# A change to a kernel

A Trainium2 kernel in raw Bass. Each change is traced through the code before it is run; then its result is given, and at the end why.

## The inputs

From the reference program:

~~~python
D_MODEL = 1024
BATCH = 1
SEQ = 512
DEPTH = 1
HY_WIDTH = 512
HY_GROUPS = 8
HY_ORDER = 2
HY_EMB = 33
HY_BANDS = (HY_EMB - 1) // 2
HY_FILT_HIDDEN = 64
HY_FAST_DECAY = 0.3
HY_SLOW_DECAY = 1.5
HY_DECAY_TARGET = 1e-2
HY_MAX_DECAY = math.log(HY_DECAY_TARGET) / HY_FAST_DECAY
HY_MIN_DECAY = math.log(HY_DECAY_TARGET) / HY_SLOW_DECAY
HY_COLS = 3 * HY_WIDTH
RW_WIDTH = 512
RW_HEAD = 64
RW_HEADS = RW_WIDTH // RW_HEAD
RW_LORA_W = 64
RW_LORA_A = 64
RW_LORA_G = 128
RW_GN_EPS = 64e-5
RW_SIZES = [RW_WIDTH, RW_WIDTH, RW_WIDTH, RW_LORA_W, RW_LORA_W, RW_LORA_A, RW_LORA_A, RW_LORA_G]
RW_OFFSETS = [sum(RW_SIZES[:i + 1]) for i in range(len(RW_SIZES) - 1)]
RW_COLS = sum(RW_SIZES)
GATE_COLS = 2 * D_MODEL
IN_COLS = HY_COLS + RW_COLS + GATE_COLS
FFN_HIDDEN = ((8 * D_MODEL + 3 * 256 - 1) // (3 * 256)) * 256
DN_ALPHA = (2.0 * DEPTH) ** 0.25
DN_BETA = (8.0 * DEPTH) ** -0.25
LN_EPS = 1e-5
DEPTH_2 = 2
N_MIXERS = 2
MLA_HEADS = 8
MLA_Q_LORA = 256
MLA_V = 128
def setup_inputs(seed=0):
    out = dict(first_inputs(seed))
    for name, value in second_inputs(seed + 1).items():
        if name != "x":
            out[name + "_2"] = value
    return out
def setup_inputs(seed=0):
    import zlib
    import numpy as np
    out = dict(_drawn_inputs(seed))
    spreads = {}
    factors = {'hy_conv_b': 8.0,
     'hy_filt_b1': 5.184,
     'hy_filt_b2': 4.902,
     'hy_filt_b3': 3.768,
     'hy_sin_freq': 8.0,
     'rw_w2': 6.246,
     'rw_a0': 8.0,
     'rw_a2': 2.994,
     'rw_k_k': 8.0,
     'rw_k_a': 6.172,
     'rw_gn_w': 8.0,
     'rw_gn_b': 8.0,
     'ln1_b': 2.724,
     'ln2_b': 2.877,
     'mla_q_norm_2': 8.0,
     'mla_kv_norm_2': 8.0,
     'hgrn_lb_logits_2': 8.0,
     'hgrn_out_norm_2': 5.924}
    for name, (base, spread) in spreads.items():
        noise = np.random.default_rng([zlib.crc32(name.encode()), seed]).standard_normal(out[name].shape)
        drawn = base * np.exp(spread * noise) if base else spread * noise
        out[name] = __import__('jax').numpy.asarray(drawn.astype(out[name].dtype))
    for name, factor in factors.items():
        out[name] = (out[name] * factor).astype(out[name].dtype)
    return out
~~~

## The kernel

This version passes the check below. Parts that the changes do not touch are left out, as marked.

~~~python
import math
from contextlib import ExitStack
import numpy as np
import concourse.bass as bass
from concourse import mybir
ALU = mybir.AluOpType
ACT = mybir.ActivationFunctionType
F32 = mybir.dt.float32
F32R = mybir.dt.float32r
I32 = mybir.dt.int32
U32 = mybir.dt.uint32
P = 128
SEQ, D = 512, 1024
TT, DT = SEQ // P, D // P
HYW, RWW = 512, 512
HALF = SEQ // 2
HT = 4
FFN = 2816
FT = FFN // P
RC = 64
NRC = SEQ // RC
# ... lines 22 to 52 left out
def shape_constants():
# ... lines 54 to 71 left out
    back = np.stack([np.cos(th).T / L, -np.sin(th).T / L])
# ... lines 73 to 104 left out
def build(nc, t, c, out):
    with ExitStack() as ctx:
# ... lines 107 to 118 left out
        def wait(eng, s, value):
            if not (isinstance(value, int) and value <= 0):
                eng.wait_ge(s, value)
# ... lines 122 to 151 left out
        PS = ctx.enter_context(nc.psum_tensor("psum_banks", [P, 8, 512], F32))
# ... lines 153 to 181 left out
        x_turned, turned_hi, x_kept = sem("x_turned"), sem("x_turned_hi"), sem("x_by_channel")
# ... lines 183 to 227 left out
        def columns(bank, w, act_, kt=DT):
# ... lines 229 to 316 left out
        def stage_hyena(params):
# ... lines 318 to 445 left out
            def back(o, ch, odd, ft):
# ... lines 447 to 451 left out
            def pe(e):
                mm = nc.tensor.matmul
                for n in range(12):
# ... lines 455 to 463 left out
                    if n in (1, 3, 5):
# ... lines 465 to 470 left out
                        for h in range(2):
                            last = mm(PS[half_(h), 4, :], fw[64 * h:64 * h + k, 64 * layer:64 * layer + 64],
# ... lines 473 to 480 left out
                    if 7 <= n < 11:
# ... lines 482 to 488 left out
                        for k in range(TT):
                            h, first = k % 2, 2 * P * (k % 2) + k // 2
                            mm(PS[:, 4 + k, :], hid[half_(h), first:first + 2 * P - 1:2], fw4[half_(h), q, :], start=True,
# ... lines 492 to 510 left out
                for ch in range(HT):
                    if ch == HT // 2:
                        e.wait_ge(ahead_kept, 1)
                    for odd in range(2):
                        back(0, ch, odd, 0)
                e.wait_ge(y_spec, 2)
                for ch in range(HT + 2):
                    if ch < HT:
                        for odd in range(2):
                            last = back(0, ch, odd, 1)
# ... lines 521 to 530 left out
                for ft in range(2):
                    e.wait_ge(y_spec, 3 + ft)
                    e.wait_ge(spec_read, 6)
                    for ch in range(HT):
                        if ch == HT // 2:
                            e.wait_ge(ahead_kept, HELD)
                        for odd in range(2):
                            last = back(1, ch, odd, ft)
                        if ft:
                            last.then_inc(y_back, 1)
            def times(eng, step, out, z, h):
                re, im = (z[:, r:r + 1, :].broadcast_to([P, 2, HYW]) for r in range(2))
                step(eng.tensor_tensor(out, re, h, ALU.mult))
                step(eng.tensor_tensor(z, im, h[:, ::-1, :], ALU.mult))
                step(eng.tensor_tensor(out[:, 0, :], out[:, 0, :], z[:, 0, :], ALU.subtract))
                step(eng.tensor_tensor(out[:, 1, :], out[:, 1, :], z[:, 1, :], ALU.add))
            def dve(e):
# ... lines 548 to 550 left out
                for n in range(12):
                    e.wait_ge(hy_scaled, n + 1)
                    b = PS[:, n % 4, :]
                    link(v.scalar_tensor_tensor(vh[:, n, 1:SEQ], b[:, 0:SEQ - 1], col("hy_conv_w", n),
                                                vh[:, n, 1:SEQ], ALU.mult, ALU.add))
                    link(v.scalar_tensor_tensor(vh[:, n, 0:SEQ - 1], b[:, 1:SEQ], col("hy_conv_w", 24 + n),
                                                vh[:, n, 0:SEQ - 1], ALU.mult, ALU.add))
# ... lines 558 to 560 left out
                    if n in (1, 3, 5):
                        layer = n // 2
                        e.wait_ge(f_sum, layer + 1)
                        link(v.tensor_scalar(arg, PS[:, 4, :], col(f"hy_filt_b{layer + 1}"), col("hy_sin_freq", layer),
                                             ALU.add, ALU.mult))
# ... lines 566 to 573 left out
                    if n in (9, 11):
# ... lines 575 to 577 left out
                        link(v.tensor_tensor(sums[o], fwd, bwd, ALU.add))
                        link(v.tensor_tensor(sums[o][0:1, 0, :], sums[o][0:1, 0, :], skip_row[:, o, :], ALU.add))
# ... lines 580 to 582 left out
                for ft in range(2):
                    e.wait_ge(even_kept, ft + 1)
                    e.wait_ge(spec, spec_no(0, ft, 1))
                    v.tensor_tensor(Hp[0][:, ft], Eb[:, ft], odd_half(ft), ALU.add)
# ... lines 587 to 589 left out
                for o in range(2):
                    def fold(ft):
# ... lines 592 to 594 left out
                        link(v.tensor_tensor(Eb[:, ft], Eb[:, ft], odd_half(ft), ALU.add))
                        e.sem_inc(spec_read, 1)
                    def filtered(ft):
                        times(v, link, Z[:, ft, 0], Eb[:, ft], Hp[o][:, ft])
                        times(v, link, Z[:, ft, 1], Mb[:, ft], Hm[o][:, ft])
                        link(v.tensor_tensor(Yeven[o][:, ft], Z[:, ft, 0], Z[:, ft, 1], ALU.add))
# ... lines 601 to 620 left out
            def pool(e):
                g = nc.gpsimd
                step = Chain(e, pool_step)
# ... lines 624 to 627 left out
                for ft in range(2):
                    even, odd = H[:, 1, ft, 0], H[:, 1, ft, 1]
                    step(g.tensor_tensor(Hm[1][:, ft], even, odd, ALU.subtract))
                    step(g.tensor_tensor(even, even, odd, ALU.add))
# ... lines 632 to 635 left out
            parts.append(dict(sp=sp, act=act, pe=pe, dve=dve, pool=pool, chunks=base + 12, end=base + 14 + HELD, starts=True))
            return raw, (y_back, 2 * HT)
        dve_count, act_count, pool_count = [0], [0], [0]
        def reduce_angle(v, link, A, R):
            link(v.tensor_scalar(R, A, 1.0 / TWO_PI, ROUND, ALU.mult, ALU.add))
            link(v.tensor_scalar(R, R, ROUND, None, ALU.subtract))
            for part in (PI_HI, PI_MID, PI_LO):
                link(v.scalar_tensor_tensor(A, R, -part, A, ALU.mult, ALU.add))
            link(v.tensor_scalar(A, A, PI_CLAMP, -PI_CLAMP, ALU.min, ALU.max))
        def stage_rwkv(raw, x_read):
            DECAY = math.exp(-0.5)
            LV = 5
            tail = {}
            a = Area("rwkv", at=0, end=LATE)
            M5 = a(2, 2 * TT, 5, RC)
            LT, Mb, L2, Mk, Bt = (M5[:, :, :, n, :] for n in range(5))
            MbBt = M5[:, :, :, 1::3, :]
            X, T, Kt = a(2, 2 * TT, RC), a(2, 2 * TT, RC), a(2, TT, P)
# ... lines 654 to 660 left out
            Am = a(2, 2 * TT, RC)
            Vt, LTm = a(TT, P), a(2, 4, 4, RC)
            Z0At, U0Wt, St = a(2, 2, 2 * TT, RC), a(2, 2, 2 * TT, RC), a(2, 2 * TT, RC)
            Z0, At, U0, Wt = (z[:, :, n] for z in (Z0At, U0Wt) for n in range(2))
            Mi = Z0
            kraw, ksq, kk, yo, ysq = (a(SEQ) for _ in range(5))
            ends2, n8, v8, omka = a(2, 2, NRC), a(2 * TT), a(2 * TT), a(HT)
            b = Area("rwkv_table", at=0, end=TT * D, first=XTOK)
            w2, a2, masks, restart, first, levels = b(SEQ), b(SEQ), b(8, RC), b(SEQ), b(2, RC).bitcast(U32), b(2 * LV, RC)
            b.at = (TT - 1) * D
            id64, g2 = b(RC), b(SEQ)
# ... lines 672 to 678 left out
                "level_masked", "level_a", "level_a_kept", "inverse_step", "inverse_kept"))
            zu_done, zu_kept, w_kept = (sem(n) for n in ("z_and_uw_sums", "z_and_first_uw_kept", "second_uw_kept"))
            maps_done, maps_kept, r_kept = (sem(n) for n in (
                "state_and_read_maps", "state_maps_kept", "read_maps_kept"))
            s_done, s_kept, ya_done, ya_kept, yb_done = (sem(n) for n in (
                "state_sum", "state_kept", "rw_y_inner", "rw_y_inner_kept", "rw_y_state"))
# ... lines 685 to 691 stand in the diff
            order = [12, 13, 14] + [g * HT + ht for ht in range(HT) for g in range(3)]
            TURNED = (3, 4, 5, 0, 1, 2, 6)
            FRONT = [("f", k) for k in range(24)]
            BEGIN = (0, 3, 5, 9, 12, 15, 18, 20, 22, 24)
            BOTH = [("f", 0), ("f", 1)]
            for k in range(12):
# ... lines 698 to 701 left out
            hf_ = lambda n: slice(RC * n, RC * n + RC)
            def after(h, name):
                return len(POST) * h + POST.index(name) + 1
# ... lines 705 to 714 left out
            def other_half(h, p):
                return hf_(h if p else 1 - h)
# ... lines 717 to 719 left out
            def spread(m, n):
                return m.rearrange("p (o c) -> p o c", o=1).broadcast_to([P, n, RC])
            def steps_of(ht):
                ahead = ht + 1 < HT
                if not ahead:
                    return [step for k in range(12) for step in ((("p", k, ht - 1), ("y", k // 2, None)) if k % 2 and k < 11
                                                                  else (("p", k, ht - 1),))] + [("y", k, None) for k in (5, 6)]
                return [(kind, k, ht + 1 if kind == "f" else ht - 1) for kind, k in BOTH if kind == "f" or ht > 0]
            def beside(ht, n, front, post, early):
                todo = steps_of(ht)
                at = lambda m: -(-m * len(todo) // (4 * LV))
                for kind, k, h in todo[at(n):at(n + 1)]:
# ... lines 732 to 752 left out
            def act(e):
# ... lines 754 to 756 left out
                early = lambda k: tail["high"](e, k)
# ... lines 758 to 767 left out
                for ht in range(HT):
                    for n, (bank, dst) in enumerate(zip(TURNED, (Bt[:, 0], Kt[:, 0], At[:, 0], Bt[:, 1], Kt[:, 1], At[:, 1], Vt))):
                        e.wait_ge(turned, 7 * ht + n + 1)
                        wait(e, yb_done, ht)
# ... lines 772 to 800 left out
                    wait(e, y_step, after(ht - 1, "end"))
                    s.activation(yo.rearrange("p (t h c) -> p t h c", t=TT, h=2), by_ck(PS[:, 0:2, 0:256]),
                                 ACT.Copy).then_inc(ya_kept, 1)
                tail["x_high"](e, 0)
                post_act(e, HT - 1, 2)
                tail["x_high"](e, 1)
                post_act(e, HT - 1, 5)
                tail["x_high"](e, 2)
                post_act(e, HT - 1, 9)
                tail["x_high"](e, 3)
                tail["act_end"](e)
# ... lines 812 to 850 left out
            def post_act(e, ht, k):
                s = nc.scalar
                if k == 2:
                    e.wait_ge(y_step, after(ht, "center"))
                    s.activation(ysq, yo, ACT.Square).then_inc(y_step, 1)
                elif k == 5:
                    e.wait_ge(y_step, after(ht, "veps"))
                    s.activation(v8, v8, ACT.Sqrt).then_inc(y_step, 1)
                elif k == 9:
                    e.wait_ge(y_step, after(ht, "scaled"))
                    s.activation(yo, yo, ACT.Identity, scale=col("rw_gn_w", ht), bias=col("rw_gn_b", ht)).then_inc(y_step, 1)
            def wide(out, lhs, rhs):
                return nc.tensor.matmul(out, lhs, rhs, start=True, stop=True)
            def head_sums(out, z):
                for tt in range(TT):
                    last = nc.tensor.matmul(out[:, 2 * tt:2 * tt + 2], z[:, tt * P:(tt + 1) * P], half_ones[:, 0:P:RC],
                                            start=True, stop=True)
                return last
            def by_head(out, z):
                for tt in range(TT):
                    for h in range(2):
                        lhs = z[:, 2 * tt + h:2 * tt + h + 1].broadcast_to([P, RC])
                        last = nc.tensor.matmul(out[RC * h:RC * h + RC, tt * P:(tt + 1) * P], lhs,
                                                ident[:, :], start=True, stop=True)
                return last
            def front_pe(e, ht, k):
                cs = slice(ht * P, (ht + 1) * P)
                if k in (0, 3):
# ... lines 879 to 885 left out
                    for d in range(2):
                        r = slice(64 * d, 64 * d + 64)
# ... lines 888 to 900 left out
            def post_pe(e, ht, k):
                if k == 0:
                    e.wait_ge(y_step, after(ht, "sum"))
                    e.wait_ge(zu_kept, 3 * min(ht + 2, HT) - 1)
                    wide(HC, half_ones[:, :], yo).then_inc(y_step, 1)
                elif k == 2:
                    wide(HD, g2[:, ht * P:(ht + 1) * P], ur[14]).then_inc(gate_done, 1)
                elif k == 3:
                    e.wait_ge(y_step, after(ht, "square"))
                    head_sums(HC, ysq).then_inc(y_step, 1)
                elif k == 7:
                    e.wait_ge(y_step, after(ht, "rs"))
                    by_head(HC, v8).then_inc(y_step, 1)
            def pe(e):
                mm, tr = nc.tensor.matmul, nc.tensor.transpose
# ... lines 916 to 923 left out
                for ht in range(HT):
                    AR = AR2[:, ht % 2]
                    wait(e, ya_kept, ht)
# ... lines 927 to 933 left out
                    e.wait_ge(chan_ready, 2 * ht + 2)
                    for d in range(2):
                        for tt in range(TT):
                            tr(PS[:, 7, hf_(4 * d + tt)], AR[RC:P, d, tt, 0, :], ident[RC:P, RC:P])
                    for d in range(2):
                        turn(3 * d, Bc[:, d])
# ... lines 940 to 945 stand in the diff
                        last.then_inc(turned, 1)
                    wait(e, y_step, after(ht - 1, "sum"))
                    turn(6, ur[2 * HT + ht])
                    e.wait_ge(by_token, 7 * ht + 6)
                    for d in range(2):
                        for tt in range(TT):
# ... lines 952 to 957 left out
                            tiles = [(p, h, slice(64 * p, 64 * p + 64), slice(tt * P + RC * h, tt * P + RC * h + RC))
                                     for p in range(2) for h in range(2)]
                            for p, h, r, ts_ in tiles:
                                mm(PS[hf_(h), bk + p, 0:P], Bc[r, d, ts_], AR[r, d, tt, :, hf_(h)], start=True, stop=True)
                            for p, h, r, ts_ in tiles:
                                mm(PS[hf_(h), bk + p, P:2 * P], Kc[r, d, ts_], AR[r, d, tt, :, hf_(h)], start=True, stop=True)
                            for p, h, r, ts_ in tiles:
                                if p == 0:
                                    mm(PS[hf_(1 - h), bk, 320:384], Bc[r, d, ts_], AR[r, d, tt, 0, hf_(h)], start=True, stop=True)
                            for p, h, r, ts_ in tiles:
                                last = mm(PS[hf_(h), bk + p, 2 * P:2 * P + RC], AR[r, d, tt, 0, hf_(h)], Bc[r, d, ts_],
                                          start=True, stop=True)
                            last.then_inc(gram, 1)
                    def level_a(lev, d):
                        e.wait_ge(lm, 2 * step_of(ht, lev, d))
                        for tt in range(TT):
                            for p in range(2):
                                for h in range(2):
                                    last = mm(PS[other_half(h, p), 2 * d + p, hf_(tt)], LTm[hf_(h), (ht * LV + lev) % 2, 2 * d + p, tt, :],
                                              T[hf_(h), d, unit(tt, p), :], start=True, stop=True)
# ... lines 978 to 981 left out
                    for d in range(2):
                        for tt in range(TT):
                            for p in range(2):
                                for h in range(2):
                                    last = mm(PS[other_half(h, p), 4 + 2 * d + p, hf_(tt)], L2[hf_(h), d, unit(tt, p), :],
                                              Vt[hf_(h), tt, 64 * p:64 * p + 64], start=True, stop=True)
                        last.then_inc(zu_done, 1)
                    def inverse_step(d, p, tt, to, lhs, rhs):
                        for h in range(2):
                            b = other_half(h, p)
                            last = mm(PS[hf_(h) if to == "T" else b, 2 * d + (p if to == "T" else 1 - p),
                                         hf_(tt if to == "T" else TT + tt)],
# ... lines 994 to 1020 left out
                    for d in range(2):
                        e.wait_ge(inv_kept, step_of(ht, LV - 1, d))
                        e.wait_ge(zu_kept, 3 * ht + d + 1)
                        for tt in range(TT):
                            for p in range(2):
                                for h in range(2):
                                    b = other_half(h, p)
                                    last = mm(two(PS[hf_(h), 2 * d + p, :])[:, :, tt, :], X[b, d, unit(tt, p), :],
                                              Z0At[b, d, :, unit(tt, p), :], start=True, stop=True)
                        last.then_inc(zu_done, 1)
                    wait(e, y_step, after(ht - 1, "end"))
                    e.wait_ge(front_read, min(ht + 2, HT))
                    quads = [(p, h, slice(64 * p, 64 * p + 64)) for p in range(2) for h in range(2)]
                    for d in range(2):
# ... lines 1035 to 1038 left out
                        for tt in range(TT):
                            for p, h, r in quads:
                                last = mm(two(PS[r, 4 + 2 * d + h, :])[:, :, tt, :], Wt[hf_(h), d, unit(tt, p), :],
                                          MbBt[hf_(h), d, unit(tt, p), :, :], start=True, stop=True)
                        last.then_inc(maps_done, 1)
                        for tt in range(TT):
                            for p, h, r in quads:
                                mm(PS[r, 2 * d + h, tt * RC:(tt + 1) * RC], Kt[hf_(h), d, tt, r], Vt[hf_(h), tt, r], start=True,
                                   stop=False)
                            for p, h, r in quads:
                                last = mm(PS[r, 2 * d + h, tt * RC:(tt + 1) * RC], Bt[hf_(h), d, unit(tt, p), :],
                                          U0[hf_(h), d, unit(tt, p), :], start=False, stop=True)
                        last.then_inc(maps_done, 1)
                    def inner(tt):
                        for n in range(4):
                            d = n // 2
                            for p, h, r in quads:
                                lhs, rhs = ((U0[hf_(h), d, unit(tt, p), :], Mb) if n % 2 == 0 else (Vt[hf_(h), tt, r], Mk))
# ... lines 1057 to 1062 stand in the diff
                        if step == 1:
                            e.wait_ge(maps_kept, 4 * ht + 4)
                        else:
                            e.wait_ge(s_kept, (NRC - 2) * ht + step - 1)
                        for d in range(2):
                            ck, was = (NRC - 1 - step, NRC - step) if d else (step, step - 1)
                            for p in range(2):
                                r = slice(64 * p, 64 * p + 64)
                                last = mm(PS[r, 2 + d, 0:RC], Mi[r, d, ck, :],
                                          St[r, d, was, :], start=True, stop=True)
                        last.then_inc(s_done, 1)
                        if step == 5 and ht == HT - 1:
                            e.wait_ge(r_kept, 2 * HT)
                            post(ht, 2)
                        if step < TT:
# ... lines 1078 to 1093 stand in the diff
                post_pe(e, HT - 1, 3)
                tail["turn"](e, 2)
                post_pe(e, HT - 1, 7)
                tail["turn"](e, 3)
                tail["pe_end"](e)
            def front_dve(e, link, ht, k):
                v = nc.vector
                AR, ends = AR2[:, ht % 2], ends2[:, ht % 2]
                r_, k_, v_ = ur[ht], ur[HT + ht], ur[2 * HT + ht]
                tt_ = lambda z: z.rearrange("p (t c) -> p t c", t=TT)
                if k in (2, 5):
                    d = k // 5
                    rev = slice(None, None, -1) if d else slice(None)
                    e.wait_ge(sigs, 4 * ht + d + 1)
                    link(v.tensor_tensor_scan(G[:, d, rev], restart, sig[:, d, rev], 0.0, ALU.mult, ALU.add))
# ... lines 1109 to 1119 left out
                elif k == 10:
                    e.wait_ge(k_raw, 2 * ht + 2)
                    link(v.tensor_tensor(k_, Kc[:, 0, :], Kc[:, 1, :], ALU.add))
# ... lines 1123 to 1134 left out
                elif k >= 16:
                    d, n = divmod(k - 16, 4)
                    e.wait_ge(exps, 6 * ht + 3 * d + 3)
                    if n == 0:
                        v.tensor_tensor(AR[:, d, :, 0, :], tt_(kk), tt_(sig[:, d, :]), ALU.mult)
                    elif n == 1:
                        v.tensor_tensor(AR[:, d, :, 1, :], tt_(r_), tt_(E0[:, d, :]), ALU.mult)
                    elif n == 2:
                        v.tensor_tensor(Bc[:, d, :], Bc[:, d, :], G[:, d, :], ALU.mult)
                    else:
                        last_ = E0[:, d, :].rearrange("p (k c) -> p k c", c=RC)[:, :, 0 if d else RC - 1]
# ... lines 1146 to 1148 left out
            def post_dve(e, link, ht, k):
                v = nc.vector
                if k == 1:
                    e.wait_ge(y_step, after(ht, "mean"))
                    v.scalar_tensor_tensor(yo, HC, -1.0 / RC, yo, ALU.mult, ALU.add).then_inc(y_step, 1)
                elif k == 4:
                    e.wait_ge(y_step, after(ht, "var"))
                    v.tensor_scalar(v8, HC[:, 0:2 * TT], 1.0 / RC, GN_EPS, ALU.mult, ALU.add).then_inc(y_step, 1)
                elif k == 6:
                    e.wait_ge(y_step, after(ht, "sd"))
                    v.reciprocal(v8, v8).then_inc(y_step, 1)
                elif k == 8:
                    e.wait_ge(y_step, after(ht, "bc"))
                    v.tensor_tensor(yo, yo, HC, ALU.mult).then_inc(y_step, 1)
                elif k == 10:
                    e.wait_ge(y_step, after(ht, "affine"))
                    v.tensor_tensor(yo, yo, ur[HT + ht], ALU.add).then_inc(y_step, 1)
                elif k == 11:
                    e.wait_ge(gate_done, ht + 1)
                    e.wait_ge(y_step, after(ht, "bonus"))
                    v.tensor_tensor(yrT[:, ht, :], yo, HD, ALU.mult).then_inc(y_step, 1)
            def dve(e):
# ... lines 1171 to 1174 left out
                early = lambda k: tail["low"](e, k)
# ... lines 1176 to 1179 left out
                link(v.tensor_scalar(omka, col("rw_k_a", 0, HT), -1.0, 1.0, ALU.mult, ALU.add))
                for n, tile in enumerate(order):
                    e.wait_ge(rw_scaled, n + 1)
                    u, bank, factor = ur[tile], tile_sums(n), half_mu[:, tile:tile + 1]
                    link(v.scalar_tensor_tensor(u[:, 1:SEQ], bank[:, 0:SEQ - 1], factor, u[:, 1:SEQ], ALU.mult, ALU.add))
                    link(v.scalar_tensor_tensor(u[:, 0:SEQ - 1], bank[:, 1:SEQ], factor, u[:, 0:SEQ - 1], ALU.mult, ALU.add))
# ... lines 1186 to 1191 left out
                for ht in range(HT):
                    AR, ends = AR2[:, ht % 2], ends2[:, ht % 2]
                    wait(e, preset, 2 * ht)
                    for d in range(2):
# ... lines 1196 to 1198 left out
                        four = lambda m: m.rearrange("p (a b c) -> p a b c", a=1, b=1).broadcast_to([P, 2, 2, RC])
                        for tt in range(0, TT, 2):
                            n = (ht * 2 + d) * TT + tt
                            bk = 2 * (n % 4)
                            two, banks = slice(tt, tt + 2), PS[:, bk:bk + 4, :]
# ... lines 1204 to 1206 left out
                            v.copy_predicated(heads(T)[:, two], four(first[:, 1 - d, :]),
                                              banks[:, :, 2 * P:2 * P + RC].rearrange("p (t q) c -> p t q c", q=2))
                            at_x = banks.rearrange("p (t b) c -> p t (b c)", t=2)[:, :, 320:704].rearrange("p t (q c) -> p t q c", q=2)
                            v.copy_predicated(heads(X)[:, two], four(first[:, d, :]), at_x[:, :, :, 0:RC]).then_inc(gram_kept, 2)
                    for lev in range(LV):
# ... lines 1212 to 1214 left out
                        for d in range(2):
                            e.wait_ge(inv_done, step_of(ht, lev, d))
                            banks = PS[:, 2 * d:2 * d + 2, :]
                            if lev + 1 < LV:
                                ts_ = half(by_bank(T[:, d]), lev, d)
                                v.tensor_tensor(ts_, ts_, half(banks[:, :, 0:256], lev, d), ALU.add)
                            xs = half(by_bank(X[:, d]), lev, d, 1)
                            v.tensor_tensor(xs, xs, half(banks[:, ::-1, 256:512], lev, d, 1), ALU.add).then_inc(inv_kept, 1)
# ... lines 1223 to 1228 left out
                    for d in range(2):
                        e.wait_ge(maps_done, 4 * ht + 2 * d + 1)
                        one = id64.rearrange("p (a b c) -> p a b c", a=1, b=1).broadcast_to([P, TT, 2, RC])
                        v.tensor_tensor(chunks_(Mi[:, d]), one, by_ck(PS[:, 4 + 2 * d:6 + 2 * d, 256:512]), ALU.add).then_inc(maps_kept, 1)
                        e.wait_ge(maps_done, 4 * ht + 2 * d + 2)
                        fall = ends[:, d, :].rearrange("p (t h o) -> p t h o", t=TT, o=1).broadcast_to([P, TT, 2, RC])
                        v.tensor_tensor(chunks_(St[:, d]), by_ck(PS[:, 2 * d:2 * d + 2, 0:256]), fall, ALU.mult).then_inc(maps_kept, 1)
                    for step in range(1, NRC - 1):
                        e.wait_ge(s_done, (NRC - 2) * ht + step)
                        e.wait_ge(maps_kept, 4 * ht + 4)
                        for d in range(2):
                            ck = NRC - 1 - step if d else step
                            ins = v.scalar_tensor_tensor(St[:, d, ck, :], PS[:, 2 + d, 0:RC],
                                                         ends[:, d, ck:ck + 1], St[:, d, ck, :], ALU.mult, ALU.add)
                        ins.then_inc(s_kept, 1)
                        late(ht, *{1: (19,), 4: (20,), 5: (21,), 6: (22, 23)}.get(step, ()))
                        if step in (2, 3):
                            d = step - 2
                            rd = AR[:, d, :, 1, :].rearrange("p t (h c) -> p t h c", h=2)
# ... lines 1248 to 1254 stand in the diff
                post_dve(e, link, HT - 1, 6)
                tail["x_low"](e, 1)
                post_dve(e, link, HT - 1, 8)
                tail["x_low"](e, 2)
                post_dve(e, link, HT - 1, 10)
                post_dve(e, link, HT - 1, 11)
                tail["x_low"](e, 3)
                tail["dve_end"](e)
# ... lines 1263 to 1268 left out
                            if not lev:
                                e.wait_ge(gram_kept, 2 * TT * ht + TT * (q // 2 + 1))
                            wait(e, a_done, (n - 2) * 2 + q // 2 + 1)
                            nc.gpsimd.tensor_tensor(LTm[:, n % 2, q], LT[:, q // 2, TT * (q % 2):TT * (q % 2) + TT, :], spread(levels[:, 2 * lev + q // 2, :], 4),
                                                    ALU.mult).then_inc(lm, 1)
            parts.append(dict(sp=sp, act=act, pe=pe, dve=dve, pool=pool, chunks=base + 15))
            tail.update(x_may_come=(("channels", chan_ready, 2 * HT), ("masked", gram_kept, 2 * TT * HT), ("levels", lm, 4 * LV * HT),
                                    ("gate", gate_done, HT), ("maps", maps_kept, 4 * HT)),
                        maps_read=(r_kept, 2 * HT), inner_kept=(ya_kept, HT), y_done=lambda n: (y_step, after(n, "end")),
                        reads_done=(y_step, after(HT - 2, "sum")), at=kv_split)
            return tail
        def stage_mix(tail):
            at = tail["at"]
            S2 = HT * SEQ
            ys = [tuple(place(f"{n}_out_{part}", STAGE + at + where, [P, HT, SEQ], F32R)
                        for part, where in zip(("hi", "lo"), places))
                  for n, places in (("hyena", (0, S2)), ("rwkv", (2 * S2, 4 * S2)))]
            a = Area("mix", at=at + 5 * S2, end=LATE)
# ... lines 1287 to 1313 left out
            def load_x(e, tt, *after):
                for s, n in after:
                    e.wait_ge(s, n)
                e.dma_start(x[:, tt, :], t["x"][0, tt * P:(tt + 1) * P, :]).then_inc(x_last if tt == TT - 1 else x_in, 16)
            def sp(e):
                for m in range(SLOTS):
                    load(e, m)
                may = {n: (s, v) for n, s, v in tail["x_may_come"]}
# ... lines 1322 to 1333 left out
            def y_high(e, k):
# ... lines 1335 to 1337 left out
                elif m:
                    e.wait_ge(*tail["y_done"](j))
                    e.wait_ge(*tail["reads_done"])
                nc.scalar.activation(ys[m][0][:, j, :], (yhT, yrT)[m][:, j, :], ACT.Copy).then_inc(y_hi, 1)
            def y_low(e, k):
                m, j = divmod(k, HT)
                e.wait_ge(y_hi, k + 1)
                nc.vector.tensor_tensor(ys[m][1][:, j, :], (yhT, yrT)[m][:, j, :], ys[m][0][:, j, :].bitcast(F32),
                                        ALU.subtract).then_inc(y_lo, 1)
            def x_banks(tt):
                b = 0 if tt % 2 else 4
                return PS[:, b:b + 2, :].rearrange("p b (c s) -> p b c s", c=4)
            def turn(e, tt):
                if tt < TT - 1:
                    e.wait_ge(x_in, 16 * TT)
                else:
                    e.wait_ge(x_last, 32)
                if tt >= 2:
                    e.wait_ge(x_kept, DT + tt - 1)
                elif tt:
                    e.wait_ge(*tail["inner_kept"])
                else:
                    e.wait_ge(*tail["maps_read"])
                for ch in range(DT):
                    last = nc.tensor.transpose(x_banks(tt)[:, ch // 4, ch % 4, :], x[:, tt, ch * P:(ch + 1) * P], ident[:, :])
                last.then_inc(x_turned, 1)
            def x_high(e, tt):
                e.wait_ge(x_turned, DT + tt + 1)
                nc.scalar.activation(by_tile(xhi, tt), x_banks(tt), ACT.Copy).then_inc(turned_hi, 1)
            def x_low(e, tt):
                e.wait_ge(turned_hi, DT + tt + 1)
                nc.vector.tensor_tensor(by_tile(xlo, tt), x_banks(tt), by_tile(xhi, tt).bitcast(F32), ALU.subtract).then_inc(x_kept, 1)
# ... lines 1370 to 1406 left out
            tail.update(high=y_high, low=y_low, x_high=x_high, x_low=x_low, turn=turn, act_end=act_end, pe_end=pe_end,
                        dve_end=lambda e: y_low(e, 2 * HT - 1))
            chan_free, chan_all = tail["x_may_come"][0][1:]
# ... lines 1410 to 1445 left out
            def dve(e):
                v = nc.vector
                for n in range(DT):
# ... lines 1449 to 1455 left out
                    v.tensor_tensor(mx[:, h, :], t1[:, h, :], t2[:, h, :], ALU.add).then_inc(sums, 1)
# ... lines 1457 to 1469 left out
        def held_rows(wdram, kt, held, seam=None):
# ... lines 1471 to 1481 left out
            def slot_of(k):
                if seam and SPLITS <= k < body:
                    rows_ = slice(2 * (k - SPLITS), 2 * (k - SPLITS) + 2)
# ... lines 1485 to 1506 left out
            def tile(e, aT, k, tt):
                wh, wl = slot_of(k)
                e.wait_ge(lo_done, base + k + 1)
                for h in range(2):
                    cs, ts_ = slice(h * 512, (h + 1) * 512), slice(tt * P, (tt + 1) * P)
# ... lines 1512 to 1531 left out
        def stage_norm(wdram, aT, kt, alpha, gsrc, bsrc, x_waits=None, starts=None, seam=None):
# ... lines 1533 to 1535 left out
            stats, mv, sd = a(TT, 12), a(TT, 2), a(TT)
# ... lines 1537 to 1543 left out
            after = base + kt
            ahead = {}
            def ahead_slot(q):
                if q < SPLITS:
                    return tuple(z[:, q, :] for z in held)
                return whi[:, (after + q) % SPLITS, :], wlo[:, (after + q) % SPLITS, :]
            def ahead_high(e, q):
                n = after + q
                e.wait_ge(weights_in[n % SLOTS], 16 * (n // SLOTS + 1))
                e.wait_ge(chunks_done, after - TAIL + 1 + q)
                nc.scalar.activation(ahead_slot(q)[0], ring[:, n % SLOTS, :], ACT.Copy).then_inc(hi_done, 1)
            def ahead_low(g):
                for q in range(SPLITS):
                    n = after + q
# ... lines 1558 to 1560 left out
            def ahead_split(e, q):
                e.wait_ge(lo_done, after + q + 1)
# ... lines 1563 to 1579 left out
            def deviation(e, tt):
                e.wait_ge(var_ready, t0 + tt + 1)
                nc.scalar.activation(sd[:, tt:tt + 1], mv[:, tt, 1:2], ACT.Sqrt).then_inc(sd_ready, 1)
# ... lines 1583 to 1608 left out
            def dve(e):
# ... lines 1610 to 1618 left out
                for tt in range(TT):
                    if tt < TT - 1:
                        e.wait_ge(summed, (TT - 1) * n0 + tt + 1)
                    else:
                        e.wait_ge(chunks_done, after)
# ... lines 1624 to 1629 left out
                    v.tensor_scalar(mv[:, tt, 1:2], mv[:, tt, 1:2], LN_EPS, None, ALU.add).then_inc(var_ready, 1)
# ... lines 1631 to 1635 left out
                    v.scalar_tensor_tensor(xt, y, sd[:, tt:tt + 1], halves(gb[:, 1, :]), ALU.mult, ALU.add).then_inc(normed, 1)
# ... lines 1637 to 1745 left out
        def stage_mla(ahead):
            PB = 4
# ... lines 1748 to 1778 left out
            mx, rs = a(PB), a(PB)
# ... lines 1780 to 1908 left out
            def latent_high(e, pair, tiles):
                e.wait_ge(lat_step, lat(pair, "scaled"))
# ... lines 1911 to 1920 left out
            def exponential(e, n):
# ... lines 1922 to 1924 left out
                nc.scalar.activation(Pm[:, n % PB, 0:N], PS[:, n % 4, 0:N], ACT.Exp, bias=mx[:, n % PB:n % PB + 1],
                                     accum_out=rs[:, n % PB:n % PB + 1]).then_inc(sc_exp, 1)
# ... lines 1927 to 2059 left out
            def dve(e):
# ... lines 2061 to 2073 left out
                def turn_part(j):
# ... lines 2075 to 2078 left out
                    v.tensor_tensor(rot[j], rot[j], R, ALU.add).then_inc(rot_step, 1)
# ... lines 2080 to 2282 left out
        def stage_hgrn():
# ... lines 2284 to 2299 left out
            eG, ms, rs = a(TT), a(TT), a(TT)
# ... lines 2301 to 2409 left out
            def act_slot(e, h, lev):
# ... lines 2411 to 2430 left out
                if lev == 2:
                    if h:
                        e.wait_ge(out_step, upto(OUT, h - 1, "var"))
                        s.activation(rs, rs, ACT.Ln).then_inc(out_step, 1)
                        e.wait_ge(out_step, upto(OUT, h - 1, "log"))
                        s.activation(rs, rs, ACT.Exp, scale=-0.5).then_inc(out_step, 1)
# ... lines 2437 to 2505 left out
            def seam_tile(e, h, lev):
# ... lines 2507 to 2517 left out
                e.wait_ge(out_step, upto(OUT, k_, "end"))
# ... lines 2519 to 2531 left out
            def starts(e, k_, tt):
                if k_ == DT - TAIL and tt == 0:
                    e.wait_ge(out_step, upto(OUT, GH - 1, "end"))
# ... lines 2535 to 2558 left out
            def out(e, h):
                z = h % 2
                mm = nc.tensor.matmul
                e.wait_ge(lev_kept, (h + 1) * KEPT)
                e.wait_ge(state_step, upto(STATE, h, "end"))
# ... lines 2564 to 2576 left out
            def pe_slot(e, h, lev):
# ... lines 2578 to 2585 left out
                if lev == 2:
                    e.wait_ge(state_step, upto(STATE, h, "ready"))
                    wait(e, state_step, upto(STATE, h - 1, "end"))
# ... lines 2589 to 2633 left out
            def channels(e, h, which):
                v, z = nc.vector, h % 2
                for j in which:
                    if j == 0:
                        e.wait_ge(g_lf, h + 1)
                        v.tensor_tensor_scan(G[:, z, :], restart, lf, 0.0, ALU.mult, ALU.add).then_inc(scanned, 1)
# ... lines 2640 to 2701 left out
            def dve_slot(e, h, lev):
# ... lines 2703 to 2714 left out
                if lev == 1:
# ... lines 2716 to 2724 left out
                    if h:
                        e.wait_ge(out_step, upto(OUT, h - 1, "ms"))
                        v.tensor_scalar(rs, ms, 1.0 / P, RMS_EPS, ALU.mult, ALU.add).then_inc(out_step, 1)
                if lev == 2:
                    if h:
                        wait(e, out_step, upto(OUT, h - 2, "turned"))
                        e.wait_ge(out_step, upto(OUT, h - 1, "rs"))
# ... lines 2732 to 2737 left out
                if lev == 4:
                    if h:
                        e.wait_ge(out_step, upto(OUT, h - 1, "turned"))
                        wait(e, out_step, upto(OUT, h - 2, "end"))
# ... lines 2742 to 2745 left out
                if lev == 5:
# ... lines 2747 to 2751 left out
                    if h < GH:
# ... lines 2753 to 2755 left out
                        for tt in range(1, TP):
                            e.wait_ge(state_step, upto(STATE, h, "kv") + tt)
                            v.scalar_tensor_tensor(S[:, tt, :], S[:, tt - 1, :], eG[:, tt - 1:tt], PS[:, 2, tt * P:(tt + 1) * P],
                                                   ALU.mult, ALU.add).then_inc(state_step, 1)
# ... lines 2760 to 2771 left out
        tail = stage_rwkv(*stage_hyena(params))
# ... lines 2773 to 2810 left out
        def _(pool):
            done = 0
            for part in parts:
# ... lines 2814 to 2823 left out
                if "low" in part:
                    first, end, low = part["low"]
# ... lines 2826 to 2854 left out
~~~

## The check

Each version is built for the chip and then run in the instruction-level simulator with its race detector on. The run must end, and the outputs must be finite and agree with the reference within bounds. A version can fail by a data race, a semaphore race, a deadlock, NaN or inf, wrong values, a read of memory that it has not written, or a refusal by the build. The simulator fills memory that was never written with NaN and refuses most reads of bytes that still belong to an earlier tile.

## Change 1, to the kernel above

~~~diff
--- before.py
+++ after.py
@@ -685,7 +685,7 @@
             rw_scaled = sem("rw_tile_scaled")
             y_step, gate_done, t_done = sem("rw_y_step"), sem("rw_gate_sum"), sem("swapped_t_sums")
             KK = ("sums", "roots", "scale", "channels")
-            POST = ("sum", "mean", "center", "square", "var", "veps", "sd", "rs", "bc", "scaled", "affine", "bonus", "end")
+            POST = ("back", "sum", "mean", "center", "square", "var", "veps", "sd", "rs", "bc", "scaled", "affine", "bonus", "end")
             base = chunk[0]
             chunk[0] += 15
             w = tiles_of(t["w_in"][0])
@@ -940,6 +940,8 @@
                         turn(3 * d + 1, Kc[:, d])
                         if ht == 0 and d:
                             e.wait_ge(rw_used, len(order))
+                        if not d:
+                            wait(e, y_step, after(ht - 1, "back"))
                         for tt in range(TT):
                             for h in range(2):
                                 last = mm(PS[hf_(1 - h), TURNED[3 * d + 2], hf_(tt)], AR[0:RC, d, tt, 0, hf_(h)], ident[0:RC, 0:RC], start=True, stop=True)
@@ -1057,6 +1059,14 @@
                                 last = mm(PS[r, h, tt * RC:(tt + 1) * RC], lhs, rhs[hf_(h), d, unit(tt, p), :],
                                           start=(n == 0), stop=(n == 3))
                         return last
+                    def reads(step):
+                        for d, was in ((0, step), (1, NRC - 1 - step)):
+                            ck = was - 1 if d else was + 1
+                            for p in range(2):
+                                r = slice(64 * p, 64 * p + 64)
+                                last = mm(PS[r, 6 - d, ck * RC:(ck + 1) * RC], St[r, d, was, :], AR[r, d, ck // 2, 1, hf_(ck % 2)],
+                                          start=True, stop=True)
+                        return last
                     e.wait_ge(maps_kept, 4 * ht + 2)
                     inner(0)
                     for step in range(1, NRC - 1):
@@ -1078,16 +1088,14 @@
                             last = inner(step)
                             if step == TT - 1:
                                 last.then_inc(ya_done, 1)
+                        elif step == TT:
+                            e.wait_ge(r_kept, 2 * ht + 2)
+                            for n in range(TT):
+                                reads(n)
+                        else:
+                            reads(step - 1)
                     e.wait_ge(s_kept, (NRC - 2) * (ht + 1))
-                    e.wait_ge(r_kept, 2 * ht + 2)
-                    for ck in range(NRC):
-                        todo = [(d, ck + 1 if d else ck - 1) for d in range(2) if 0 <= (ck + 1 if d else ck - 1) < NRC]
-                        for d, was in todo:
-                            for p in range(2):
-                                r = slice(64 * p, 64 * p + 64)
-                                last = mm(PS[r, 6, ck * RC:(ck + 1) * RC], St[r, d, was, :], AR[r, d, ck // 2, 1, hf_(ck % 2)],
-                                          start=(d, was) == todo[0], stop=(d, was) == todo[-1])
-                    last.then_inc(yb_done, 1)
+                    reads(NRC - 2).then_inc(yb_done, 1)
                 tail["turn"](e, 0)
                 post_pe(e, HT - 1, 0)
                 tail["turn"](e, 1)
@@ -1248,7 +1256,10 @@
                             v.tensor_tensor(rd, rd, by_ck(PS[:, 4 + 2 * d:6 + 2 * d, 0:256]), ALU.add).then_inc(r_kept, 1)
                     e.wait_ge(ya_kept, ht + 1)
                     e.wait_ge(yb_done, ht + 1)
-                    v.tensor_tensor(yo, yo, PS[:, 6, :], ALU.add).then_inc(y_step, 1)
+                    back, ahead_ = slice(0, SEQ - RC), slice(RC, SEQ)
+                    v.tensor_tensor(yo[:, back], yo[:, back], PS[:, 5, back], ALU.add).then_inc(y_step, 1)
+                    e.wait_ge(y_step, after(ht, "back"))
+                    v.tensor_tensor(yo[:, ahead_], yo[:, ahead_], PS[:, 6, ahead_], ALU.add).then_inc(y_step, 1)
                 post_dve(e, link, HT - 1, 1)
                 tail["x_low"](e, 0)
                 post_dve(e, link, HT - 1, 4)
~~~

### Trace

1. The diff by hunk.
   - `POST` gains "back" in front, so there are 14 names and `after(h, name)` is renumbered.
   - The PE wait on `after(ht - 1, "back")` precedes the d=0 transposes into bank `TURNED[2]` = 5.
   - New `reads(step)` puts d=0 in bank `6 - 0` = 6 and d=1 in bank 5. It reads `St` and `AR[..., 1, ...]`.
   - The loop runs `reads(0..3)` at step 4, then `reads(step - 1)`. The tail `for ck` loop becomes `reads(NRC - 2).then_inc(yb_done, 1)`.
   - DVE adds bank 5 columns 0:448 to `yo`, waits "back", and then adds bank 6 columns 64:512.

2. Semaphore numbering. For ht=0, "back" is 1, "sum" 2, "end" 14. DVE increments `y_step` once for each of the two adds. `post_pe` 0 then makes "mean" = 3. Thirteen increments came from the old chain and one is new, so the count fits 14 per ht. The printed users name steps through `after`, including `y_done` and `reads_done`, so they shift together. The second add waits for "back" before it increments, so that wait is met only by the first add.

3. Indices of `reads`, NRC = 8.
   - Step 0: d=0 was 0, ck 1; d=1 was 7, ck 6.
   - Step 3: d=0 was 3, ck 4; d=1 was 4, ck 3.
   - Step 6: d=0 was 6, ck 7; d=1 was 1, ck 0.
   
   Bank 6 gets columns 64:512 and bank 5 gets 0:448. These match `ahead_ = slice(RC, SEQ)` and `back = slice(0, SEQ - RC)`. No unwritten column is read.

4. Is each `St[was]` kept before its read? At step 4 PE has waited `s_kept` for `6*ht + 3`, so states through step 3 stand, and `reads(0..3)` are covered. Step 5 waits for 4 and runs `reads(4)`; step 6 waits for 5 and runs `reads(5)`. The final `reads(6)` follows `e.wait_ge(s_kept, (NRC - 2) * (ht + 1))`. States 0 and 7 come with `maps_kept` 4*ht + 4, waited at step 1. Closed.

5. Is `AR[..., 1, ...]` ready, and are banks 5 and 6 free? DVE adds `PS[:, 4 + 2 * d:6 + 2 * d, 0:256]` into AR at its steps 2 and 3, with `r_kept` each. PE waits `r_kept, 2 * ht + 2` at step 4 before the first read. The upper halves of those banks were read with `maps_kept`. Could that wait deadlock? DVE step 3 needs only `s_done` of step 3, issued on PE before step 4, so no cycle forms.

6. Accumulation bits. Each matmul of `reads` has start=True, stop=True, and no group stays open in bank 5 or 6. The Trainium skill's PSUM page says first_mm clears bits and not data, so neighbouring columns keep their results. `inner` accumulates in banks 0 and 1 only (`PS[r, h, ...]`). The operands are 64 rows at matching partitions, as in the removed loop. That is legal.

7. The next reuse of bank 5 between heads. For ht ≥ 1, the transposes of `AR[0:RC, 0, tt, 0]` go to bank 5. The added `wait(e, y_step, after(ht - 1, "back"))` orders them after DVE's read. Bank 6 is `turn(6, ...)`, behind `after(ht - 1, "sum")`, which comes after both adds. Banks 3 and 4 for the first turns are not read by the two adds. Between ht 0..3 the new bank is guarded.

8. The reuse of bank 5 after the last head, ht = 3. PE issues `reads(NRC - 2).then_inc(yb_done, 1)` and next `tail["turn"](e, 0)`. In `x_banks`, `b = 0 if tt % 2 else 4`, so tt=0 gives `PS[:, 4:6, :]`, banks 4 and 5. `turn` transposes ch 0..3 into bank 4 and ch 4..7 into bank 5, 128 columns each, so all of bank 5 is overwritten.

9. What holds `turn(e, 0)` back? For tt=0 it waits `e.wait_ge(x_in, 16 * TT)` and `e.wait_ge(*tail["maps_read"])`. The latter is `maps_read=(r_kept, 2*HT)`, met at DVE step 3 of ht=3, and PE has already waited for that value at its step 4. It says nothing of the new adds. Under the old code it sufficed: bank 5 was last read with `r_kept`, and the result sat only in bank 6.

10. Does `x_in` bring the order? The x loads draw on `x_may_come`: `chan_ready` 2*HT, `gram_kept`, `lm`, `gate_done` HT and `maps_kept` 4*HT. The gate sum for the last head is issued at `if step == 5 and ht == HT - 1`, before `yb_done`. All five precede the adds. The SP lines 1322 to 1333 are left out, but the named gates contain neither "back" nor a later `y_step` of the last head. The x loads can finish during steps 5 and 6.

11. The reader on the other side: `e.wait_ge(ya_kept, ht + 1)` and `e.wait_ge(yb_done, ht + 1)`, then `v.tensor_tensor(yo[:, back], yo[:, back], PS[:, 5, back], ALU.add)`. It can start only when `reads(6)` has completed, the very instruction in front of `turn(e, 0)` on PE. The add and the transposes into bank 5 are therefore released together, on two engines, with no wait between them. The printed wait for "sum" in `post_pe(e, HT - 1, 0)` comes only after `turn(e, 0)`. The write-after-read hazard on bank 5 is open. The PSUM page also makes simultaneous access by two engines to one bank and quadrant a collision.

12. Other tail users. `turn(e, 1)` goes to banks 0 and 1 behind `inner_kept`, and `turn(e, 2)` returns to banks 4 and 5 behind `x_kept`. `x_low` 0 follows the adds on DVE. The bank numbers of `HC` and `HD` stand in left-out lines and are not needed here.

13. Weighing. The recurrence, indices, accumulation flags and per-head reuse all hold. The one fault is the last head: `turn(e, 0)` overwrites bank 5 while DVE may still read the backward half from it, because `maps_read` still names `r_kept`. The race detector needs only the missing order, so a data race should be reported before any comparison of values.

Verdict before the run: it fails with a data race (chance of passing: 4 in 100).

### Result

The version failed with a data race.

~~~text
PsumBankConflict: PSUM bank conflict (core 0): DVE READ(psum_banks) and the earlier PE WRITE(psum_banks) both use PSUM bank 5, partitions 0-31, and nothing orders them: the earlier instruction is PE instruction #4503 and engine DVE is only synchronized with PE instructions through #4495.
Prior Instruction I-8343 :  PE Matmult out=[dt.float32@psum_banks_set+2944:[[4096, 128], [1, 128]]] in=[dt.float32@ident_55_set:[[128, 128], [1, 128]], dt.float32@x_by_token_52_set+896:[[4096, 128], [1, 128]]] start_tensor_calc=True stop_tensor_calc=True is_transpose=True tile_size=(128, 128) tile_position=(0, 0)  update:S[x_turned]++1
Current Instruction I-17209 : DVE TensorTensor wait:S[rw_y_state]>=4 out=[dt.float32@rwkv_buffer_22_88_set:[[512, 128], [1, 448]]] in=[dt.float32@rwkv_buffer_22_88_set:[[512, 128], [1, 448]], dt.float32@psum_banks_set+2560:[[4096, 128], [1, 448]]] op=AluOpType.add  update:S[rw_y_step]++1
~~~

## Trying a fix

Steps 8 to 11 found it. Offset 2944 is bank 5, column 384, from input column 896: `ch` 7 of `turn(e, 0)`. PE #4503 lies eight transposes past #4495, the final `reads(6)` matmul. The DVE READ at 2560, 448 wide, is the "back" add, so `turn` needs that step.

~~~diff
--- before.py
+++ after.py
@@ -1097,4 +1097,5 @@
                     e.wait_ge(s_kept, (NRC - 2) * (ht + 1))
                     reads(NRC - 2).then_inc(yb_done, 1)
+                e.wait_ge(y_step, after(HT - 1, "back"))
                 tail["turn"](e, 0)
                 post_pe(e, HT - 1, 0)
~~~

PE now holds the transposes into banks 4 and 5 until the last "back" add has read bank 5. That add needs only `yb_done`, `ya_kept` and earlier DVE work, none of it behind this wait, so no cycle forms. The "sum" increment follows "back" on DVE, so the count is ordered. Bank 6 is untouched by `turn`. The remaining risk is a conflict in left-out lines that this stop hid. Chance of passing: 88 in 100.

The patched version passed the check.

The pass confirms that the missing order was the one between the "back" add and `turn(e, 0)`; the patched version was not run on a chip. The patch cures the fault and keeps the whole change. It gives up the overlap of that add with the tt = 0 transposes, including the four into bank 4, which the add does not read. The other place to mend is `maps_read=(r_kept, 2 * HT)`, whose wait in `turn` adds nothing here, since PE has already waited for that value at its step 4.

## Why change 1 failed

The deciding rule is in the message and in the Trainium skill's PSUM page: two engines must not use one bank and quadrant at once. Before the change, `r_kept` protected these lines, because its increment came with DVE's last read of bank 5. That page says the hardware does not arbitrate, raises `PSUM_COLLISION` and mostly returns wrong data to readers, so an overlap would harm a chip too (not run).

The trace in hindsight. Steps 8 to 11 decided it, with the right pair, bank and missing wait.
Step 5 is false in "DVE step 3 needs only `s_done` of step 3": that step also waits `e.wait_ge(maps_kept, 4 * ht + 4)`, which DVE has already incremented itself, and it follows `late(ht, 19)` in DVE order, which rests partly on left-out lines. The patched version keeps both and ran to its end, so the lack of a deadlock stands.
Step 7's "the new bank is guarded" rests partly on left-out front and turn lines. The patched version keeps that guard and passes.
Step 10's timing of the x loads was a guess from partly hidden SP waits. The message settles that nothing orders the write against the read.
No second fault was named, and the patched version showed none.

To carry over. When a change makes a result live longer in a PSUM bank, find every later access to that bank by another engine, including the next stage's borrowed banks, and check that some wait orders it after the new last read and not only after the old one.
